# A change to a kernel

A Trainium2 kernel in Tile. Each change is traced through the code before it is run; then its result is given, and at the end why.

## The inputs

From the reference program:

~~~python
D_MODEL = 1024
BATCH = 1
SEQ = 256
DEPTH = 2
GRID_W = 64
CTX_LEN = 256
HEAD_DIM = 64
ATTN_WIDTH = D_MODEL // 2
N_HEADS = ATTN_WIDTH // HEAD_DIM
N_KV_HEADS = N_HEADS // 4
GQA_GROUP = N_HEADS // N_KV_HEADS
KV_WIDTH = N_KV_HEADS * HEAD_DIM
ROPE_PAIRS = HEAD_DIM // 4
ROPE_THETA = 10000.0
Q_BLOCK = 128
ATTN_SCALE = HEAD_DIM ** -0.5
LRU_WIDTH = D_MODEL // 4
LRU_BLOCKS = 4
LRU_BLOCK = LRU_WIDTH // LRU_BLOCKS
LRU_CONV_W = 4
LRU_PAD = (2, 1)
LRU_C = 8.0
SC_WIDTH = D_MODEL // 4
SC_CONV_W = 3
SC_PAD = (1, 1)
MIX_WIDTH = ATTN_WIDTH + LRU_WIDTH + SC_WIDTH
IN_WIDTH = ATTN_WIDTH + 2 * KV_WIDTH + 2 * LRU_WIDTH + 3 * SC_WIDTH
D_FF = (8 * D_MODEL // 3 + 127) // 128 * 128
N_MOD = 9
EPS = 1e-6
kernel_name = 'hymba_style_diffusion_hybrid_block'
_drawn_inputs = setup_inputs
def setup_inputs(seed: int = 0) -> dict:
    key = jax.random.key(seed)
    ks = jax.random.split(key, 24)
    f32 = jnp.float32
    def nrm(k, shape, scale):
        return jax.random.normal(k, shape, f32) * scale
    a_pow = jax.random.uniform(ks[18], (DEPTH, 2, LRU_WIDTH), f32, 0.9, 0.999)
    a_base = a_pow ** (1.0 / LRU_C)
    return {
        'x': nrm(ks[0], (BATCH, SEQ, D_MODEL), 1.0),
        'c': nrm(ks[1], (BATCH, D_MODEL), 1.0),
        'ctx': nrm(ks[2], (BATCH, CTX_LEN, D_MODEL), 1.0),
        'c_ctx': nrm(ks[3], (D_MODEL,), 1.0),
        'w_mod': nrm(ks[4], (DEPTH, D_MODEL, N_MOD * D_MODEL), 0.5 * D_MODEL ** -0.5),
        'b_mod': nrm(ks[5], (DEPTH, N_MOD * D_MODEL), 0.02),
        'norm_g': 1.0 + nrm(ks[6], (DEPTH, 3, D_MODEL), 0.02),
        'w_ffn_in': nrm(ks[7], (DEPTH, 2, D_MODEL, 2 * D_FF), D_MODEL ** -0.5),
        'w_ffn_out': nrm(ks[8], (DEPTH, 2, D_FF, D_MODEL), D_FF ** -0.5),
        'w_in': nrm(ks[9], (DEPTH, D_MODEL, IN_WIDTH), D_MODEL ** -0.5),
        'q_norm_g': 1.0 + nrm(ks[10], (DEPTH, HEAD_DIM), 0.02),
        'k_norm_g': 1.0 + nrm(ks[11], (DEPTH, HEAD_DIM), 0.02),
        'lru_conv_w': nrm(ks[12], (DEPTH, LRU_CONV_W, LRU_WIDTH), LRU_CONV_W ** -0.5),
        'lru_conv_b': nrm(ks[13], (DEPTH, LRU_WIDTH), 0.02),
        'lru_wa': nrm(ks[14], (DEPTH, 2, LRU_BLOCKS, LRU_BLOCK, LRU_BLOCK), LRU_BLOCK ** -0.5),
        'lru_ba': nrm(ks[15], (DEPTH, 2, LRU_WIDTH), 0.02),
        'lru_wx': nrm(ks[16], (DEPTH, 2, LRU_BLOCKS, LRU_BLOCK, LRU_BLOCK), LRU_BLOCK ** -0.5),
        'lru_bx': nrm(ks[17], (DEPTH, 2, LRU_WIDTH), 0.02),
        'lru_lambda': jnp.log(a_base) - jnp.log1p(-a_base),
        'sc_conv_w': nrm(ks[19], (DEPTH, SC_CONV_W, SC_WIDTH), SC_CONV_W ** -0.5),
        'sc_conv_b': nrm(ks[20], (DEPTH, SC_WIDTH), 0.02),
        'grp_norm_g': 1.0 + nrm(ks[21], (DEPTH, MIX_WIDTH), 0.02),
        'w_out': nrm(ks[22], (DEPTH, MIX_WIDTH, D_MODEL), MIX_WIDTH ** -0.5),
        'final_norm_g': 1.0 + nrm(ks[23], (D_MODEL,), 0.02),
    }
def setup_inputs(seed=0):
    import zlib
    import numpy as np
    out = dict(_drawn_inputs(seed))
    spreads = {}
    factors = {'norm_g': 4.97,
     'q_norm_g': 8.0,
     'k_norm_g': 8.0,
     'lru_conv_b': 3.232,
     'lru_ba': 23.888,
     'lru_bx': 8.0,
     'sc_conv_b': 64.0,
     'grp_norm_g': 5.916,
     'final_norm_g': 8.427}
    for name, (base, spread) in spreads.items():
        noise = np.random.default_rng([zlib.crc32(name.encode()), seed]).standard_normal(out[name].shape)
        drawn = base * np.exp(spread * noise) if base else spread * noise
        out[name] = __import__('jax').numpy.asarray(drawn.astype(out[name].dtype))
    for name, factor in factors.items():
        out[name] = (out[name] * factor).astype(out[name].dtype)
    return out
~~~

## The kernel

This version passes the check below. Parts that the changes do not touch are left out, as marked.

~~~python
from contextlib import ExitStack
import numpy as np
import concourse.bass as bass
import concourse.tile as tile
from concourse import mybir
from concourse._compat import with_exitstack
F32 = mybir.dt.float32
F32R = mybir.dt.float32r
BF16 = mybir.dt.bfloat16
AF = mybir.ActivationFunctionType
OP = mybir.AluOpType
AX = mybir.AxisListType
DEPTH, D, KD, SEQ, CTX = 2, 1024, 8, 256, 256
NT = SEQ + CTX
DFF, MF, HALF = 2816, 22, 11
HD, NH, NKV = 64, 8, 2
EPS = 1e-6
NEG = -0.5
CS, XS = (0, CTX), (CTX, NT)
RAWB, NTP, NF = 4, 49, 3
P_BMOD, P_NG, P_GRP, P_FIN = 0, 144, 192, 208
P_LCW, P_LCB, P_SCW, P_SCB = 216, 232, 236, 248
P_BA, P_BX, P_LAM, NPAR = 252, 260, 268, 276
def spread(ws, ms, skip=0):
    out, done = list(ws[:skip]), 0
    ws = ws[skip:]
    for i, w in enumerate(ws):
        out.append(w)
        want = (i + 1) * len(ms) // len(ws)
        out += ms[done:want]
        done = want
    return out
def mods(l, *which):
    return [("m", l, m, t) for m in which for t in range(8)]
def ffn_units(l, f):
    u = []
    for hf in range(2):
        for m in range(hf * HALF, (hf + 1) * HALF):
            u += [("wi", l, f, m, 0), ("wi", l, f, m, 1)]
        u += [("wo", l, f, hf, i) for i in range(HALF)]
    return u
def mix_units(l):
    u = [("mi", l, c) for c in (768, 896, 1024, 1152)]
    u += [("kv", l, i) for i in range(2)] + [("q", l, i) for i in range(4)]
    u += [("mi", l, c) for c in (1536, 1792, 1280, 1664, 1920, 1408)]
    u += [("mo", l, p, m) for p in range(2) for m in range(4)]
    return u
HEAD0 = 8
def plan():
    first = [("m", 0, m, t) for t in range(8) for m in (1, 0)]
    p = spread(ffn_units(0, 0), mods(0, 2, 3, 4, 5, 6, 7), HEAD0 + 2)
    p = first[:2] + p[:HEAD0] + first[2:] + p[HEAD0:]
    p += mix_units(0)
    p += spread(ffn_units(0, 1), mods(0, 8) + mods(1, 0, 1, 2, 3, 4), 6)
    p += spread(ffn_units(1, 0), mods(1, 5, 6, 7, 8), 6)
    p += mix_units(1)
    p += ffn_units(1, 1)
    return p
@with_exitstack
def hybrid_block_kernel(ctx: ExitStack, tc, wpk, xin, pp, cc, qkg, rope, lruw, ident, out):
    nc = tc.nc
    PLAN = plan()
    WPOS = [i for i, u in enumerate(PLAN) if u[0] != "m"]
    const = ctx.enter_context(tc.tile_pool(name="const", bufs=1))
    wp = ctx.enter_context(tc.tile_pool(name="wp", bufs=5))
    tp = ctx.enter_context(tc.tile_pool(name="tp", bufs=NTP))
    psum = ctx.enter_context(tc.tile_pool(name="psum", bufs=8, space=bass.MemoryType.PSUM))
    act, vec = nc.scalar.activation, nc.vector
    stt, tt, ts = vec.scalar_tensor_tensor, vec.tensor_tensor, vec.tensor_scalar
    def f(ap):
        return ap.bitcast(F32)
    def bank():
        t = psum.tile([128, 512], F32, tag="p", name="ps")
        return t
    def T(dt=F32, name="t"):
        t = tp.tile([128, 512], dt, tag="t", name=name)
        return t
    def split(hi, lo, src):
        act(hi, src, AF.Copy)
        tt(lo, src, f(hi), OP.subtract)
    def raw4(name):
        r = wp.tile([128, 1024], F32, tag="raw", name=name, bufs=RAWB + 3)
        return r
    raws = {}
    nxt_dma = [0]
    def dma_to(i):
        while nxt_dma[0] <= min(i, len(PLAN) - 1):
            j = nxt_dma[0]
            r = raw4("raw")
            nc.sync.dma_start(r, wpk[j])
            raws[j] = r
            nxt_dma[0] += 1
    CB = {}
    def load_cb():
        for v in range(2):
            CB[v] = raw4("cb")
            nc.sync.dma_start(CB[v], cc[v].partition_broadcast(128))
            act(CB[v], CB[v], AF.Silu)
    xT = const.tile([128, KD, NT], F32)
    pps = const.tile([128, NPAR], F32)
    load_cb()
    nc.scalar.dma_start(xT[:, 0:4], xin[:, 0:4])
    nc.scalar.dma_start(xT[:, 4:8], xin[:, 4:8])
    nc.scalar.dma_start(pps, pp)
    dma_to(RAWB - 1)
    idf = const.tile([128, 128], F32)
    nc.scalar.dma_start(idf, ident)
    qkb = const.tile([128, DEPTH, 2, HD], F32)
    nc.scalar.dma_start(qkb, qkg.partition_broadcast(128))
    rp = const.tile([128, 2, 2, HD], F32)
    nc.scalar.dma_start(rp, rope)
    idr = const.tile([128, 128], F32R)
    act(idr, idf, AF.Copy)
    eps = const.tile([128, 1], F32)
    vec.memset(eps, EPS)
    tiny = const.tile([128, 1], F32)
    vec.memset(tiny, 1e-30)
    ones = {}
    for n in (1024, 512, 256):
        t = const.tile([128, 128], F32, name=f"ones{n}")
        vec.memset(t, 1.0 / n)
        ones[n] = t
    vp = const.tile([128, 4, NKV, 2, 192], F32R, name="vp")
    modT = const.tile([128, DEPTH, 72, 2], F32)
    ngn = const.tile([128, DEPTH, 3, 8], F32)
    ts(ngn, pps[:, P_NG:P_NG + 48].rearrange("p (l n k) -> p l n k", l=2, n=3), NEG, None, op0=OP.mult)
    grn = const.tile([128, DEPTH, 8], F32)
    ts(grn, pps[:, P_GRP:P_GRP + 16].rearrange("p (l k) -> p l k", l=2), NEG, None, op0=OP.mult)
    fin = const.tile([128, 8], F32)
    ts(fin, pps[:, P_FIN:P_FIN + 8], NEG, None, op0=OP.mult)
    sph = const.tile([128, 8], F32)
    hb = const.tile([128, 16], F32)
    def lru_consts():
        lam = pps[:, P_LAM:P_LAM + 8]
        e_, s_, s2, q_, m_ = (const.tile([128, 8], F32, name=f"spt{i}") for i in range(5))
        act(e_, lam, AF.Abs)
        act(e_, e_, AF.Exp, scale=-1.0)
        ts(s_, e_, 2.0, None, op0=OP.add)
        vec.reciprocal(s_, s_)
        tt(s_, s_, e_, OP.mult)
        tt(s2, s_, s_, OP.mult)
        ts(q_, s2, 1.0 / 17, 1.0 / 15, op0=OP.mult, op1=OP.add)
        for n in (13, 11, 9, 7, 5, 3, 1):
            tt(q_, q_, s2, OP.mult)
            ts(q_, q_, 1.0 / n, None, op0=OP.add)
        tt(q_, q_, s_, OP.mult)
        ts(m_, lam, -1.0, 0.0, op0=OP.mult, op1=OP.max)
        stt(sph, q_, 2.0, m_, op0=OP.mult, op1=OP.add)
        ts(sph, sph, -4.0, None, op0=OP.mult)
        ts(hb, pps[:, P_BA:P_BA + 16], 0.5, None, op0=OP.mult)
    def rope_tables(l):
        r = T(name="rt").rearrange("p (a b c d) -> p a b c d", a=2, b=2, c=2)
        for s in range(2):
            g = qkb[:, l, s, :]
            gv = g.rearrange("p (a h i) -> p a h i", a=2, h=2)
            for j in range(2):
                tt(r[:, 0, s, j, :], rp[:, 0, j, :], g, OP.mult)
                for h in range(2):
                    dst = r[:, 1, s, j, :].rearrange("p (a h i) -> p a h i", a=2, h=2)
                    src = rp[:, 1, j, :].rearrange("p (a h i) -> p a h i", a=2, h=2)
                    tt(dst[:, :, h], src[:, :, h], gv[:, :, 1 - h], OP.mult)
        return r
    def mod_col(l, m, t, v):
        return modT[:, l, m * 8 + t, v:v + 1]
    def mod_unit(l, m, t, raw):
        for v in range(2):
            junk = tp.tile([128, 1024], BF16, tag="t", name="junk")
            stt(junk, raw, 1.0, CB[v], op0=OP.mult, op1=OP.mult, accum_out=mod_col(l, m, t, v))
        if l == 0 and m < 2:
            ks = slice(t, t + 1)
        elif t == 7:
            ks = slice(0, 8)
        else:
            return
        n = ks.stop - ks.start
        mv = modT[:, l, m * 8 + ks.start:m * 8 + ks.stop, :]
        c = P_BMOD + l * 72 + m * 8
        b = pps[:, c + ks.start:c + ks.stop]
        tt(mv, mv, b[:, :, None].to_broadcast([128, n, 2]), OP.add)
        if m in (1, 4, 7):
            g = ngn[:, l, m // 3, ks]
            stt(mv, mv, 1.0, g[:, :, None].to_broadcast([128, n, 2]), op0=OP.add, op1=OP.mult)
        elif m in (2, 8):
            ts(mv, mv, 0.5, None, op0=OP.mult)
    ready = {}
    nxt = [0]
    def advance(i):
        while nxt[0] <= min(i, len(PLAN) - 1):
            j = nxt[0]
            u = PLAN[j]
            r = raws.pop(j)
            if u[0] == "m":
                mod_unit(u[1], u[2], u[3], r)
            elif j < WPOS[HEAD0]:
                parts = [(T(F32R, "w0h"), T(F32R, "w0l")) for _ in range(2)]
                for p, (hi, lo) in enumerate(parts):
                    split(hi, lo, r[:, p * 512:(p + 1) * 512])
                ready[j] = [tuple(x[:, i * 128:(i + 1) * 128] for x in p) for p in parts for i in range(4)]
            else:
                hi = wp.tile([128, 1024], F32R, tag="hi", name="hi")
                lo = wp.tile([128, 1024], F32R, tag="lo", name="lo")
                split(hi, lo, r)
                if u[0] in ("kv", "q"):
                    ready[j] = (hi, lo)
                else:
                    ready[j] = [(hi[:, i * 128:(i + 1) * 128], lo[:, i * 128:(i + 1) * 128]) for i in range(8)]
            nxt[0] += 1
            dma_to(j + RAWB)
    nw = [0]
    def get(key, ahead=2):
        n = nw[0]
        assert PLAN[WPOS[n]] == key, (PLAN[WPOS[n]], key)
        advance(WPOS[min(n + ahead, len(WPOS) - 1)])
        nw[0] += 1
        return ready.pop(WPOS[n])
    def mm3(ps, w, x, first, last):
        (wh, wl), (xh, xl) = w, x
        nc.tensor.matmul(ps, wh, xh, start=first, stop=False)
        nc.tensor.matmul(ps, wh, xl, start=False, stop=False)
        nc.tensor.matmul(ps, wl, xh, start=False, stop=last)
    def vof(cols):
        return [(s, v) for s, v in ((CS, 0), (XS, 1)) if cols[0] <= s[0] and s[1] <= cols[1]]
    class Ssq:
        def __init__(self, n, late=0):
            self.left, self.late = {}, late
            self.n = n
            self.acc = T(name="acc")
            self.loose = {}
        def add(self, src, cols):
            a, b = cols
            i = self.left.get(cols, 0)
            if i == 0:
                for c, v in list(self.left.items()):
                    if c[0] <= a and b <= c[1]:
                        i = v
            self.left[cols] = i + 1
            if i == 0:
                act(self.acc[:, a:b], src, AF.Square)
                return
            sq = T(name="sq")
            act(sq[:, a:b], src, AF.Square)
            if i >= self.n - self.late:
                self.loose.setdefault(cols, []).append(sq)
            else:
                tt(self.acc[:, a:b], self.acc[:, a:b], sq[:, a:b], OP.add)
        def sums(self, cols):
            out = [self.acc]
            for c, v in self.loose.items():
                if c[0] <= cols[0] and cols[1] <= c[1]:
                    out += v
            return out
    def rstd_m2(ssq, n, cols):
        a, b = cols
        st = bank()
        parts = ssq.sums(cols)
        for i, x in enumerate(parts):
            nc.tensor.matmul(st[:, a:b], ones[n], x[:, a:b], start=i == 0, stop=i == len(parts) - 1)
        r0, r1 = T(name="r0"), T(name="r1")
        act(r1[:, a:b], st[:, a:b], AF.Ln, bias=eps)
        act(r0[:, a:b], r1[:, a:b], AF.Exp, scale=-0.5)
        tt(r1[:, a:b], r0[:, a:b], r0[:, a:b], OP.mult)
        stt(r1[:, a:b], st[:, a:b], EPS, r1[:, a:b], op0=OP.add, op1=OP.mult)
        stt(r0[:, a:b], r1[:, a:b], -3.0, r0[:, a:b], op0=OP.add, op1=OP.mult)
        return r0
    FULL, PARTS = (0, NT), [CS, XS]
    LNEXP = "natural_log_exp_and_others"
    ACC = {}
    class Ada:
        def __init__(self, l, n):
            self.l, self.n = l, n
            self.h = [(T(F32R, "hh"), T(F32R, "hl")) for _ in range(KD)]
            self.rs = {}
        def stat(self, cols):
            rs = rstd_m2(ACC[0], D, cols)
            for s, v in vof(cols):
                self.rs[v] = rs
        def make(self, k, cols):
            l, n = self.l, self.n
            hh, hl = self.h[k]
            t = T(name="ht")
            for (a, b), v in vof(cols):
                stt(t[:, a:b], xT[:, k, a:b], mod_col(l, 3 * n + 1, k, v), self.rs[v][:, a:b], op0=OP.mult, op1=OP.mult)
                act(hh[:, a:b], t[:, a:b], AF.Identity, bias=mod_col(l, 3 * n, k, v))
                stt(hl[:, a:b], t[:, a:b], mod_col(l, 3 * n, k, v), f(hh[:, a:b]), op0=OP.add, op1=OP.subtract)
        def at(self, k, cols):
            return [x[:, cols[0]:cols[1]] for x in self.h[k]]
    def residual(l, m, k, ps, cols):
        for (a, b), v in vof(cols):
            stt(xT[:, k, a:b], ps[:, a:b], mod_col(l, m, k, v), xT[:, k, a:b], op0=OP.mult, op1=OP.add)
    def square(k, cols):
        ACC[0].add(xT[:, k, cols[0]:cols[1]], cols)
    def head(h, units, parts, hook=None):
        for cols in parts:
            h.stat(cols)
        ps = [bank() for _ in units]
        for cols in parts:
            a, b = cols
            for k in range(KD):
                if hook:
                    hook(k)
                h.make(k, cols)
                for i, (u, need) in enumerate(units):
                    if cols[0] < need:
                        continue
                    mm3(ps[i][:, a:b], u[k], h.at(k, cols), k == 0, k == KD - 1)
        return ps
    def ffn(l, w, cols, parts, nh, hook=None):
        a, b = cols
        n = 0 if w == 0 else 2
        h = Ada(l, n)
        last_silu = None
        for hf in range(2):
            g = []
            for i in range(HALF):
                m = hf * HALF + i
                if hf == 0 and i < nh:
                    if i == 0:
                        us = [(get(("wi", l, w, j // 2, j % 2), 0 if hook else 2), 0) for j in range(2 * nh)]
                        hps = head(h, us, parts, hook)
                    pg, pu = hps[2 * i], hps[2 * i + 1]
                else:
                    pg, pu = bank(), bank()
                    for s, p in enumerate((pg, pu)):
                        u = get(("wi", l, w, m, s))
                        for k in range(KD):
                            mm3(p[:, a:b], u[k], h.at(k, cols), k == 0, k == KD - 1)
                gf = T(name="gf")
                last_silu = act(gf[:, a:b], pg[:, a:b], AF.Silu).ins
                tt(gf[:, a:b], gf[:, a:b], pu[:, a:b], OP.mult)
                gh, gl = T(F32R, "gh"), T(F32R, "gl")
                split(gh[:, a:b], gl[:, a:b], gf[:, a:b])
                g.append((gh, gl))
            if hf == 1:
                with tc.issue_after(last_silu):
                    nc.scalar.preload_act_table_set(LNEXP)
                ACC[0] = Ssq(8, 2 if cols == FULL else 1)
            tiles = []
            nu = 0
            if hf == 0 or cols != FULL:
                passes = [(range(8), [cols])]
            else:
                passes = [(range(6), [cols]), (range(6, 8), PARTS)]
            for mos, cps in passes:
                for cp in cps:
                    for mo in mos:
                        po = bank()
                        for k in range(HALF):
                            while mo * HALF + k >= len(tiles):
                                tiles += get(("wo", l, w, hf, nu))
                                nu += 1
                            gk = [x[:, cp[0]:cp[1]] for x in g[k]]
                            mm3(po[:, cp[0]:cp[1]], tiles[mo * HALF + k], gk, k == 0, k == HALF - 1)
                        residual(l, 3 * n + 2, mo, po, cp)
                        if hf == 1:
                            square(mo, cp)
    def mixer(l, last):
        oc = XS if last else (0, NT)
        a0 = oc[0]
        ns = 1 if last else 2
        qt0 = 2 if last else 0
        parts = [CS, XS]
        def sv(t):
            return t.rearrange("p (s c) -> p s c", s=2)
        def par(c):
            return pps[:, c:c + 1]
        h = Ada(l, 1)
        lw = raw4("lw")
        nc.sync.dma_start(lw, lruw[l].rearrange("p a b -> p (a b)"))
        us = [(get(("mi", l, c)), 0 if c < 1024 else a0) for c in (768, 896, 1024, 1152)]
        hps = head(h, us, parts)
        ucs, gels = [], []
        for ct in range(2):
            up = tp.tile([128, 2, 260], F32, tag="up", name="up", bufs=2)
# ... lines 374 to 383 left out
        for ct in range(2):
# ... lines 385 to 387 left out
            act(gel, pg, AF.Square)
            ts(gel, gel, 0.044715, 1.0, op0=OP.mult, op1=OP.add)
            tt(gel, gel, pg, OP.mult)
            tanhs.append(act(gel, gel, AF.Tanh, scale=0.7978845608028654).ins)
            stt(gel, gel, 1.0, pg, op0=OP.add, op1=OP.mult)
            gels.append(gel)
        pk = [bank() for _ in range(4)]
        for i in range(2):
            u = [x.rearrange("p (k c) -> p k c", k=4) for x in get(("kv", l, i))]
            for k in range(4):
                for t in range(4):
                    kk = 4 * i + k
                    mm3(pk[t][:, 0:256], h.at(kk, (t * 128, t * 128 + 128)), (u[0][:, k], u[1][:, k]), kk == 0, kk == 7)
        krow = T(name="krow").rearrange("p (t d) -> p t d", t=4)
        for t in range(4):
            act(krow[:, t, :], pk[t][:, 0:128], AF.Copy)
            v = vp[:, t, :, 0, 64:128]
            src = pk[t][:, 128:256].rearrange("p (s d) -> p s d", s=2)
            act(v, src, AF.Copy)
            tt(vp[:, t, :, 1, 64:128], src, f(v), OP.subtract)
        hsum = []
        for ct in range(2):
            hd = []
            uc = ucs[ct]
            for d in range(2):
                th = []
                for z in range(2):
                    ps = bank()
                    c = d * 4 + z * 2 + ct
                    nc.tensor.matmul(ps, lw[:, c * 128:(c + 1) * 128], uc, start=True, stop=True)
# ... lines 418 to 423 left out
                tl = T(name="tl")
                act(tl, th[0], AF.Tanh, scale=spc, bias=spc)
                tanhs.append(act(th[0], th[0], AF.Exp, scale=spc, bias=spc).ins)
                a2 = T(name="a2")
                act(a2, th[0], AF.Square)
                stt(a2, a2, 1.0, tl, op0=OP.add, op1=OP.mult)
                hd.append((th, tl, a2))
            hsum.append(hd)
        with ExitStack() as es:
            for t in tanhs:
                es.enter_context(tc.issue_after(t))
            nc.scalar.preload_act_table_set(LNEXP)
            for ct in range(2):
                for d in range(2):
                    a2 = hsum[ct][d][2]
                    act(a2, a2, AF.Ln, scale=-0.25, bias=tiny)
                    act(a2, a2, AF.Exp, scale=0.5)
        for ct in range(2):
            uc = ucs[ct]
# ... lines 443 to 454 left out
            stt(uc[:, a0:], uc[:, a0:], 0.5, gels[ct], op0=OP.mult, op1=OP.mult)
        pq = {t: bank() for t in range(qt0, 4)}
        for i in range(4):
            u = [x.rearrange("p (k c) -> p k c", k=2) for x in get(("q", l, i))]
            for k in range(2):
                for t in range(qt0, 4):
                    kk = 2 * i + k
                    mm3(pq[t], h.at(kk, (t * 128, t * 128 + 128)), (u[0][:, k], u[1][:, k]), kk == 0, kk == 7)
        def head_rstd(sq, shape, scale):
            r, x, y = (const.tile(shape, F32, tag=f"hr{shape[2]}{i}", name="hr") for i in range(3))
            vec.tensor_reduce(r, sq, axis=AX.X, op=OP.add)
            ts(r, r, 1.0 / HD, EPS, op0=OP.mult, op1=OP.add)
            with ExitStack() as es:
                for t in tanhs:
                    es.enter_context(tc.issue_after(t))
                act(x, r, AF.Ln)
                act(x, x, AF.Exp, scale=-0.5)
            tt(y, x, x, OP.mult)
            tt(y, y, r, OP.mult)
            ts(y, y, -0.5, 1.5, op0=OP.mult, op1=OP.add)
            stt(r, y, scale, x, op0=OP.mult, op1=OP.mult)
            return r
        def rotate(ps, rs, n, s, t):
            w = n * 64
            qn = T(name="qn")[:, 0:w].rearrange("p (h d) -> p h d", d=64)
            tt(qn, ps.rearrange("p (h d) -> p h d", d=64), rs[:, :, None].to_broadcast([128, n, 64]), OP.mult)
            o = T(name="qo")[:, 0:w].rearrange("p (h d) -> p h d", d=64)
            if t < 2:
                tt(o, qn, qkb[:, l, s, :][:, None, :].to_broadcast([128, n, 64]), OP.mult)
                return o
            q2 = T(name="q2")[:, 0:w].rearrange("p (h d) -> p h d", d=64)
            tt(o, qn, rt[:, 0, s, t - 2, :][:, None, :].to_broadcast([128, n, 64]), OP.mult)
            qv = qn.rearrange("p h (a z i) -> p h a z i", a=2, z=2)
            q2v = q2.rearrange("p h (a z i) -> p h a z i", a=2, z=2)
            rv = rt[:, 1, s, t - 2, :].rearrange("p (a z i) -> p a z i", a=2, z=2)
            for z in range(2):
                tt(q2v[:, :, :, z], qv[:, :, :, 1 - z], rv[:, None, :, z].to_broadcast([128, n, 2, 16]), OP.mult)
            tt(o, o, q2, OP.add)
            return o
# ... lines 494 to 496 left out
        sq = T(name="sq").rearrange("p (t d) -> p t d", t=4)
        act(sq, krow, AF.Square)
        ks = head_rstd(sq.rearrange("p t (h d) -> p t h d", d=64), [128, 4, 2], 1.0)
# ... lines 500 to 503 left out
        for kv in range(NKV):
            for z in range(2):
                ps = bank()
                for t in range(4):
                    nc.tensor.transpose(ps[:, t * 128:(t + 1) * 128].bitcast(F32R),
                                        kr[t][:, kv, z].rearrange("p a d -> p (a d)"), idr)
                kt = T(F32R, "kT")
                act(kt, ps, AF.Copy)
                kT.append(kt)
        qr = {}
        for t in range(qt0, 4):
            sq = T(name="sq")
            act(sq, pq[t], AF.Square)
            qs = head_rstd(sq.rearrange("p (o h d) -> p o h d", o=1, d=64), [128, 1, 8], float(HD) ** -0.5)
            o = rotate(pq[t], qs[:, 0], NH, 0, t)
            for hf in range(2):
                rr = T(F32R, "qr").rearrange("p (h z d) -> p h z d", h=4, z=2)
                split(rr[:, :, 0], rr[:, :, 1], o[:, hf * 4:hf * 4 + 4])
                qr[t, hf] = rr
        def proj(c):
            u = get(("mi", l, c))
            ps = bank()
            for k in range(KD):
                mm3(ps[:, a0:], u[k], h.at(k, oc), k == 0, k == KD - 1)
            return ps
        sc, scs = [], {}
        def sc_step(ct, i):
# ... lines 531 to 534 left out
            elif i == 1:
                pss = proj(1792 + 128 * ct)
                pd = tp.tile([128, 2, 260], F32, tag="up", name="pd", bufs=2)
# ... lines 538 to 560 left out
        mg = [(T(F32R, "mh"), T(F32R, "ml")) for _ in range(KD)]
        def softmax(s, hd):
            kv = hd // 4
            P = []
            for g in ([(0, 1)] if s == 0 else [(2,), (3,)]):
                n = len(g)
                w = 512 // n
                nb = const.tile([128, 2], F32, tag="nb", name="nb", bufs=8)[:, 0:n]
                sm = const.tile([128, 2], F32, tag="sm", name="sm", bufs=8)[:, 0:n]
                p, ps = T(name="P"), bank()
                for j, t in enumerate(g):
                    for z in range(2):
                        nc.tensor.matmul(ps[:, j * w:(j + 1) * w], qT[hd][:, t * 128:(t + 1) * 128],
                                         kT[2 * kv + z][:, 0:w], start=z == 0, stop=z == 1)
                vec.tensor_reduce(nb, ps.rearrange("p (j c) -> p j c", j=n), axis=AX.X, op=OP.max, negate=True)
                for j in range(n):
                    act(p[:, j * w:(j + 1) * w], ps[:, j * w:(j + 1) * w], AF.Exp, bias=nb[:, j:j + 1],
                        accum_out=sm[:, j:j + 1])
                vec.reciprocal(sm, sm)
                for j in range(n):
                    pj = p[:, j * w:(j + 1) * w]
                    ts(pj, pj, sm[:, j:j + 1], None, op0=OP.mult)
                    P.append(pj)
            return P
        outs = {0: [], 1: []}
        ssq = {}
        pts = {}
        def values(s, hd, P):
            cols = parts[s]
            nk = 2 if s == 0 else 4
            hp, e, kv = hd // 2, hd % 2, hd // 4
            for k0 in range(0, nk, 2):
# ... lines 593 to 624 left out
        def merge(ts_, n, k0):
            q = Ssq(2, 1)
            for p in ts_:
                q.add(p[:, a0:], oc)
            rs = rstd_m2(q, n, oc)
            for i, p in enumerate(ts_):
                k = k0 + i
                stt(p[:, a0:], p[:, a0:], grn[:, l, k:k + 1], rs[:, a0:], op0=OP.mult, op1=OP.mult)
                split(mg[k][0][:, a0:], mg[k][1][:, a0:], p[:, a0:])
        wos = {}
        def out_part(m):
            if m % 2 == 0:
                wos[0] = get(("mo", l, 0, m // 2))
            ps = bank()
            for k in range(4):
                mm3(ps[:, a0:], wos[0][4 * (m % 2) + k], [x[:, a0:] for x in mg[4 + k]], k == 0, k == 3)
            residual(l, 5, m, ps, oc)
# ... lines 642 to 647 left out
        for i, it in enumerate(items):
            P = nxt_p
            if i + 1 < len(items):
                nxt_p = softmax(*items[i + 1])
            values(*it, P)
            want = (i + 1) * len(fill) // len(items)
            for x in fill[done:want]:
                x()
            done = want
        ACC[0] = Ssq(8, 2)
        u = [get(("mo", l, 1, i)) for i in range(4)]
        for cols in parts[1 if last else 0:]:
            a, b = cols
            for m in range(8):
                ps = bank()
                for k in range(4):
                    mm3(ps[:, a:b], u[m // 2][4 * (m % 2) + k], [x[:, a:b] for x in mg[k]], k == 0, k == 3)
                residual(l, 5, m, ps, cols)
                square(m, cols)
    vp_zero = const.tile([128, 64], F32)
    vec.memset(vp_zero, 0.0)
    for z in (0, 128):
        act(vp[:, :, :, :, z:z + 64].rearrange("p a b c d -> p (a b c) d"),
            vp_zero[:, None, :].to_broadcast([128, 16, 64]), AF.Copy)
    ACC[0] = Ssq(8, 7)
    nc.scalar.preload_act_table_set(LNEXP)
    for k in range(KD):
        square(k, FULL)
    ffn(0, 0, FULL, [FULL], HEAD0 // 2, lambda k: advance(PLAN.index(("m", 0, 0, k))))
    lru_consts()
    mixer(0, False)
    load_cb()
    ffn(0, 1, FULL, PARTS, 2)
    ffn(1, 0, FULL, PARTS, 2)
    mixer(1, True)
    ffn(1, 1, XS, [XS], 2)
    rs = rstd_m2(ACC[0], D, XS)
    for k in range(KD):
        y = T(name="y")
        stt(y[:, 256:], xT[:, k, 256:], fin[:, k:k + 1], rs[:, 256:], op0=OP.mult, op1=OP.mult)
        nc.sync.dma_start(out[:, k, :], y[:, 256:])
def _pack(i):
    f32 = np.float32
    wi, wo, win, wout, wmod = (np.asarray(i[n]) for n in ("w_ffn_in", "w_ffn_out", "w_in", "w_out", "w_mod"))
    P = plan()
    wpk = np.empty((len(P), 128, 1024), f32)
    def kt(a):
        return a.reshape(-1, 128, a.shape[1]).transpose(1, 0, 2)
    for j, u in enumerate(P):
        l = u[1]
        if u[0] == "m":
            c = u[2] * 1024 + u[3] * 128
            wpk[j] = wmod[l][:, c:c + 128].T
        elif u[0] == "wi":
            c = u[4] * DFF + u[3] * 128
            wpk[j].reshape(128, 8, 128)[:] = kt(wi[l, u[2]][:, c:c + 128])
        elif u[0] == "wo":
            for t in range(8):
                mo, k = divmod(u[4] * 8 + t, HALF)
                k += u[3] * HALF
                wpk[j][:, t * 128:(t + 1) * 128] = wo[l, u[2]][k * 128:(k + 1) * 128, mo * 128:(mo + 1) * 128]
# ... lines 709 to 718 left out
    def feat(a):
        a = np.asarray(a)
        return a.reshape(-1, 128).T
    pp = np.concatenate([feat(i[n]) for n in (
        "b_mod", "norm_g", "grp_norm_g", "final_norm_g", "lru_conv_w", "lru_conv_b",
        "sc_conv_w", "sc_conv_b", "lru_ba", "lru_bx", "lru_lambda")], axis=1)
    x = np.concatenate([np.asarray(i["ctx"])[0], np.asarray(i["x"])[0]], axis=0)
    xin = np.ascontiguousarray(x.T.reshape(8, 128, NT).transpose(1, 0, 2))
    cc = np.stack([np.asarray(i["c_ctx"]), np.asarray(i["c"])[0]])
    qkg = np.stack([np.asarray(i["q_norm_g"]), np.asarray(i["k_norm_g"])], axis=1)
    lw = np.zeros((DEPTH, 128, 8, 128), f32)
    wa, wx = np.asarray(i["lru_wa"]), np.asarray(i["lru_wx"])
    for l in range(DEPTH):
        for d in range(2):
            for z, w in enumerate((wa, wx)):
                for ct in range(2):
                    for s in range(2):
# ... lines 736 to 738 left out
    c = np.tile(np.arange(64), rows).astype(f32)
    inv = (f32(10000.0) ** (-np.arange(16, dtype=f32) / f32(16))).astype(f32)
    ang = np.stack([r[:, None] * inv, c[:, None] * inv], axis=1)
    cos, sin = np.cos(ang), np.sin(ang)
    ct_ = np.stack([cos, cos], axis=2).reshape(SEQ, HD)
    st_ = np.stack([-sin, sin], axis=2).reshape(SEQ, HD)
    rope = np.stack([ct_, st_]).reshape(2, 2, 128, HD).transpose(2, 0, 1, 3).astype(f32)
    return dict(wpk=wpk, xin=xin, pp=pp, cc=cc, qkg=qkg, rope=rope, lruw=lw, ident=np.eye(128, dtype=f32))
def kernel(**inputs):
    import concourse.bacc as _bacc
    import concourse.tile as _tile
    from concourse.bass_utils import run_bass_kernel_spmd as _run
    nc = _bacc.Bacc("TRN2", target_bir_lowering=False, num_devices=1)
    arrays, args = {}, []
    for name, a in _pack(inputs).items():
        a = np.ascontiguousarray(a)
        arrays[f"in_{name}_dram"] = a
        args.append(nc.dram_tensor(f"in_{name}_dram", a.shape, mybir.dt.from_np(a.dtype), kind="ExternalInput").ap())
    args.append(nc.dram_tensor("out_0_dram", (128, KD, SEQ), F32, kind="ExternalOutput").ap())
    with _tile.TileContext(nc) as tc:
        hybrid_block_kernel(tc, *args)
    r = _run(nc, [arrays], core_ids=[0])
    y = np.asarray(r.results[0]["out_0_dram"])
    return np.ascontiguousarray(y.transpose(2, 1, 0).reshape(1, SEQ, D))
~~~

## The check

Each version is built for the chip and then run in the instruction-level simulator with its race detector on. The run must end, and the outputs must be finite and agree with the reference within bounds. A version can fail by a data race, a semaphore race, a deadlock, NaN or inf, wrong values, a read of memory that it has not written, or a refusal by the build. The simulator fills memory that was never written with NaN and refuses most reads of bytes that still belong to an earlier tile. Tile gives a tile its slot at its first write; tiles of one tag take their slots in the order in which the code first writes them, while other ready work may be reordered; a deadlock over slots is found when the kernel is built.

## Change 1, to the kernel above

~~~diff
--- before.py
+++ after.py
@@ -17,7 +17,7 @@
 EPS = 1e-6
 NEG = -0.5
 CS, XS = (0, CTX), (CTX, NT)
-RAWB, NTP, NF = 4, 49, 3
+RAWB, NTP, NF, HSTAT, ACTN = 4, 48, 5, 4, 1
 P_BMOD, P_NG, P_GRP, P_FIN = 0, 144, 192, 208
 P_LCW, P_LCB, P_SCW, P_SCB = 216, 232, 236, 248
 P_BA, P_BX, P_LAM, NPAR = 252, 260, 268, 276
@@ -46,10 +46,11 @@
     u += [("mo", l, p, m) for p in range(2) for m in range(4)]
     return u
 HEAD0 = 8
+KORD = (4, 5, 6, 7, 0, 1, 2, 3)
 def plan():
-    first = [("m", 0, m, t) for t in range(8) for m in (1, 0)]
     p = spread(ffn_units(0, 0), mods(0, 2, 3, 4, 5, 6, 7), HEAD0 + 2)
-    p = first[:2] + p[:HEAD0] + first[2:] + p[HEAD0:]
+    first = [("m", 0, m, t) for t in range(4) for m in (1, 0)]
+    p = [("p", 0, m, i) for m in (1, 0) for i in range(4)] + p[:HEAD0] + first + p[HEAD0:]
     p += mix_units(0)
     p += spread(ffn_units(0, 1), mods(0, 8) + mods(1, 0, 1, 2, 3, 4), 6)
     p += spread(ffn_units(1, 0), mods(1, 5, 6, 7, 8), 6)
@@ -57,10 +58,10 @@
     p += ffn_units(1, 1)
     return p
 @with_exitstack
-def hybrid_block_kernel(ctx: ExitStack, tc, wpk, xin, pp, cc, qkg, rope, lruw, ident, out):
+def hybrid_block_kernel(ctx: ExitStack, tc, wpk, xin, pp, cc, cct, qkg, rope, lruw, ident, out):
     nc = tc.nc
     PLAN = plan()
-    WPOS = [i for i, u in enumerate(PLAN) if u[0] != "m"]
+    WPOS = [i for i, u in enumerate(PLAN) if u[0] not in "mp"]
     const = ctx.enter_context(tc.tile_pool(name="const", bufs=1))
     wp = ctx.enter_context(tc.tile_pool(name="wp", bufs=5))
     tp = ctx.enter_context(tc.tile_pool(name="tp", bufs=NTP))
@@ -90,21 +91,37 @@
             nc.sync.dma_start(r, wpk[j])
             raws[j] = r
             nxt_dma[0] += 1
+    LNEXP = "natural_log_exp_and_others"
     CB = {}
     def load_cb():
         for v in range(2):
             CB[v] = raw4("cb")
             nc.sync.dma_start(CB[v], cc[v].partition_broadcast(128))
             act(CB[v], CB[v], AF.Silu)
+    def first_cb():
+        for v in range(2):
+            for j in range(2):
+                ps = bank()
+                nc.tensor.matmul(ps, ones[1024][0:1, :], crow[2 * v + j][0:1, :], start=True, stop=True)
+                act(CB[v][:, j * 512:(j + 1) * 512], ps, AF.Copy, scale=1024.0)
     xT = const.tile([128, KD, NT], F32)
     pps = const.tile([128, NPAR], F32)
-    load_cb()
-    nc.scalar.dma_start(xT[:, 0:4], xin[:, 0:4])
-    nc.scalar.dma_start(xT[:, 4:8], xin[:, 4:8])
+    idf = const.tile([128, 128], F32)
+    ccT = const.tile([128, KD, 2], F32)
+    nc.scalar.dma_start(ccT, cct)
+    crow = [T(name="crow") for _ in range(4)]
+    for j in range(4):
+        nc.scalar.dma_start(crow[j][0:1, :], cc[j // 2, j % 2 * 512:j % 2 * 512 + 512].unsqueeze(0))
     nc.scalar.dma_start(pps, pp)
-    dma_to(RAWB - 1)
-    idf = const.tile([128, 128], F32)
     nc.scalar.dma_start(idf, ident)
+    act(ccT, ccT, AF.Silu)
+    for r in crow:
+        act(r[0:1, :], r[0:1, :], AF.Silu)
+    CB.update({v: raw4("cb") for v in range(2)})
+    dma_to(3)
+    nc.sync.dma_start(xT[:, 4:8], xin[:, 4:8])
+    nc.sync.dma_start(xT[:, 0:4], xin[:, 0:4])
+    nc.scalar.preload_act_table_set(LNEXP)
     qkb = const.tile([128, DEPTH, 2, HD], F32)
     nc.scalar.dma_start(qkb, qkg.partition_broadcast(128))
     rp = const.tile([128, 2, 2, HD], F32)
@@ -167,16 +184,29 @@
             junk = tp.tile([128, 1024], BF16, tag="t", name="junk")
             stt(junk, raw, 1.0, CB[v], op0=OP.mult, op1=OP.mult, accum_out=mod_col(l, m, t, v))
         if l == 0 and m < 2:
-            ks = slice(t, t + 1)
+            mod_finish(l, m, slice(t, t + 1))
         elif t == 7:
-            ks = slice(0, 8)
-        else:
-            return
+            mod_finish(l, m, slice(0, 8))
+    mp = {}
+    def mod_products(m, i, raw):
+        if i == 0:
+            mp[m] = bank()
+        for j in range(2):
+            nc.tensor.matmul(mp[m][0:2, :], ccT[:, 2 * i + j, :], raw[:, j * 512:(j + 1) * 512],
+                             start=i + j == 0, stop=i + j == 4)
+        if i == 3:
+            row = T(name="modrow")
+            act(row[0:2, :], mp[m][0:2, :], AF.Copy)
+            pt = bank()
+            for t in range(4):
+                nc.tensor.transpose(pt[:, 2 * t:2 * t + 2], row[0:2, t * 128:(t + 1) * 128], idf[0:2, 0:2])
+            mod_finish(0, m, slice(4, 8), pt[:, 0:8].rearrange("p (t v) -> p t v", v=2))
+    def mod_finish(l, m, ks, src=None):
         n = ks.stop - ks.start
         mv = modT[:, l, m * 8 + ks.start:m * 8 + ks.stop, :]
         c = P_BMOD + l * 72 + m * 8
         b = pps[:, c + ks.start:c + ks.stop]
-        tt(mv, mv, b[:, :, None].to_broadcast([128, n, 2]), OP.add)
+        tt(mv, mv if src is None else src, b[:, :, None].to_broadcast([128, n, 2]), OP.add)
         if m in (1, 4, 7):
             g = ngn[:, l, m // 3, ks]
             stt(mv, mv, 1.0, g[:, :, None].to_broadcast([128, n, 2]), op0=OP.add, op1=OP.mult)
@@ -191,7 +221,9 @@
             r = raws.pop(j)
             if u[0] == "m":
                 mod_unit(u[1], u[2], u[3], r)
-            elif j < WPOS[HEAD0]:
+            elif u[0] == "p":
+                mod_products(u[2], u[3], r)
+            elif WPOS[4] <= j < WPOS[HEAD0]:
                 parts = [(T(F32R, "w0h"), T(F32R, "w0l")) for _ in range(2)]
                 for p, (hi, lo) in enumerate(parts):
                     split(hi, lo, r[:, p * 512:(p + 1) * 512])
@@ -263,8 +295,8 @@
         stt(r0[:, a:b], r1[:, a:b], -3.0, r0[:, a:b], op0=OP.add, op1=OP.mult)
         return r0
     FULL, PARTS = (0, NT), [CS, XS]
-    LNEXP = "natural_log_exp_and_others"
     ACC = {}
+    DEFER = {}
     class Ada:
         def __init__(self, l, n):
             self.l, self.n = l, n
@@ -290,19 +322,31 @@
     def square(k, cols):
         ACC[0].add(xT[:, k, cols[0]:cols[1]], cols)
     def head(h, units, parts, hook=None):
-        for cols in parts:
-            h.stat(cols)
+        order = KORD if hook else range(KD)
+        late = DEFER.pop(0, [])
+        for x in late[:1]:
+            x()
+        if hook:
+            h.rs = {0: first_stat, 1: first_stat}
+        else:
+            h.stat(parts[0])
+        for x in late[1:]:
+            x()
         ps = [bank() for _ in units]
-        for cols in parts:
+        for j, cols in enumerate(parts):
             a, b = cols
-            for k in range(KD):
+            for i, k in enumerate(order):
+                if i == HSTAT and j + 1 < len(parts):
+                    h.stat(parts[j + 1])
                 if hook:
                     hook(k)
                 h.make(k, cols)
-                for i, (u, need) in enumerate(units):
+                for q, (p, (u, need)) in enumerate(zip(ps, units)):
                     if cols[0] < need:
                         continue
-                    mm3(ps[i][:, a:b], u[k], h.at(k, cols), k == 0, k == KD - 1)
+                    if hook and i == 0:
+                        units[q] = u, need = get(u, int(q + 1 < len(units))), need
+                    mm3(p[:, a:b], u[k], h.at(k, cols), i == 0, i == KD - 1)
         return ps
     def ffn(l, w, cols, parts, nh, hook=None):
         a, b = cols
@@ -315,7 +359,8 @@
                 m = hf * HALF + i
                 if hf == 0 and i < nh:
                     if i == 0:
-                        us = [(get(("wi", l, w, j // 2, j % 2), 0 if hook else 2), 0) for j in range(2 * nh)]
+                        us = [("wi", l, w, j // 2, j % 2) for j in range(2 * nh)]
+                        us = [(u if hook else get(u), 0) for u in us]
                         hps = head(h, us, parts, hook)
                     pg, pu = hps[2 * i], hps[2 * i + 1]
                 else:
@@ -336,23 +381,27 @@
                 ACC[0] = Ssq(8, 2 if cols == FULL else 1)
             tiles = []
             nu = 0
+            def out_tile(mo, cp):
+                nonlocal nu
+                po = bank()
+                for k in range(HALF):
+                    while mo * HALF + k >= len(tiles):
+                        tiles.extend(get(("wo", l, w, hf, nu)))
+                        nu += 1
+                    gk = [x[:, cp[0]:cp[1]] for x in g[k]]
+                    mm3(po[:, cp[0]:cp[1]], tiles[mo * HALF + k], gk, k == 0, k == HALF - 1)
+                residual(l, 3 * n + 2, mo, po, cp)
+                if hf == 1:
+                    square(mo, cp)
             if hf == 0 or cols != FULL:
-                passes = [(range(8), [cols])]
+                for mo in range(8):
+                    out_tile(mo, cols)
             else:
-                passes = [(range(6), [cols]), (range(6, 8), PARTS)]
-            for mos, cps in passes:
-                for cp in cps:
-                    for mo in mos:
-                        po = bank()
-                        for k in range(HALF):
-                            while mo * HALF + k >= len(tiles):
-                                tiles += get(("wo", l, w, hf, nu))
-                                nu += 1
-                            gk = [x[:, cp[0]:cp[1]] for x in g[k]]
-                            mm3(po[:, cp[0]:cp[1]], tiles[mo * HALF + k], gk, k == 0, k == HALF - 1)
-                        residual(l, 3 * n + 2, mo, po, cp)
-                        if hf == 1:
-                            square(mo, cp)
+                for mo in range(6):
+                    out_tile(mo, cols)
+                for mo in (6, 7):
+                    out_tile(mo, CS)
+                DEFER[0] = [lambda mo=mo: out_tile(mo, XS) for mo in (6, 7)]
     def mixer(l, last):
         oc = XS if last else (0, NT)
         a0 = oc[0]
@@ -392,19 +441,13 @@
             stt(gel, gel, 1.0, pg, op0=OP.add, op1=OP.mult)
             gels.append(gel)
         pk = [bank() for _ in range(4)]
-        for i in range(2):
+        def kv_part(i):
             u = [x.rearrange("p (k c) -> p k c", k=4) for x in get(("kv", l, i))]
             for k in range(4):
                 for t in range(4):
                     kk = 4 * i + k
                     mm3(pk[t][:, 0:256], h.at(kk, (t * 128, t * 128 + 128)), (u[0][:, k], u[1][:, k]), kk == 0, kk == 7)
-        krow = T(name="krow").rearrange("p (t d) -> p t d", t=4)
-        for t in range(4):
-            act(krow[:, t, :], pk[t][:, 0:128], AF.Copy)
-            v = vp[:, t, :, 0, 64:128]
-            src = pk[t][:, 128:256].rearrange("p (s d) -> p s d", s=2)
-            act(v, src, AF.Copy)
-            tt(vp[:, t, :, 1, 64:128], src, f(v), OP.subtract)
+        kv_part(0)
         hsum = []
         for ct in range(2):
             hd = []
@@ -429,6 +472,14 @@
                 stt(a2, a2, 1.0, tl, op0=OP.add, op1=OP.mult)
                 hd.append((th, tl, a2))
             hsum.append(hd)
+        kv_part(1)
+        krow = T(name="krow").rearrange("p (t d) -> p t d", t=4)
+        for t in range(4):
+            act(krow[:, t, :], pk[t][:, 0:128], AF.Copy)
+            v = vp[:, t, :, 0, 64:128]
+            src = pk[t][:, 128:256].rearrange("p (s d) -> p s d", s=2)
+            act(v, src, AF.Copy)
+            tt(vp[:, t, :, 1, 64:128], src, f(v), OP.subtract)
         with ExitStack() as es:
             for t in tanhs:
                 es.enter_context(tc.issue_after(t))
@@ -460,8 +511,8 @@
                 for t in range(qt0, 4):
                     kk = 2 * i + k
                     mm3(pq[t], h.at(kk, (t * 128, t * 128 + 128)), (u[0][:, k], u[1][:, k]), kk == 0, kk == 7)
-        def head_rstd(sq, shape, scale):
-            r, x, y = (const.tile(shape, F32, tag=f"hr{shape[2]}{i}", name="hr") for i in range(3))
+        def head_rstd(sq, shape, scale, t=0):
+            r, x, y = (const.tile(shape, F32, tag=f"hr{shape[2]}{i}{t}", name="hr") for i in range(3))
             vec.tensor_reduce(r, sq, axis=AX.X, op=OP.add)
             ts(r, r, 1.0 / HD, EPS, op0=OP.mult, op1=OP.add)
             with ExitStack() as es:
@@ -476,8 +527,10 @@
             return r
         def rotate(ps, rs, n, s, t):
             w = n * 64
-            qn = T(name="qn")[:, 0:w].rearrange("p (h d) -> p h d", d=64)
-            tt(qn, ps.rearrange("p (h d) -> p h d", d=64), rs[:, :, None].to_broadcast([128, n, 64]), OP.mult)
+            qn = ps.rearrange("p (h d) -> p h d", d=64)
+            if rs is not None:
+                qn = T(name="qn")[:, 0:w].rearrange("p (h d) -> p h d", d=64)
+                tt(qn, ps.rearrange("p (h d) -> p h d", d=64), rs[:, :, None].to_broadcast([128, n, 64]), OP.mult)
             o = T(name="qo")[:, 0:w].rearrange("p (h d) -> p h d", d=64)
             if t < 2:
                 tt(o, qn, qkb[:, l, s, :][:, None, :].to_broadcast([128, n, 64]), OP.mult)
@@ -510,16 +563,16 @@
                 kt = T(F32R, "kT")
                 act(kt, ps, AF.Copy)
                 kT.append(kt)
-        qr = {}
+        qr, qs = {}, {}
         for t in range(qt0, 4):
             sq = T(name="sq")
             act(sq, pq[t], AF.Square)
-            qs = head_rstd(sq.rearrange("p (o h d) -> p o h d", o=1, d=64), [128, 1, 8], float(HD) ** -0.5)
-            o = rotate(pq[t], qs[:, 0], NH, 0, t)
+            o = rotate(pq[t], None, NH, 0, t)
             for hf in range(2):
                 rr = T(F32R, "qr").rearrange("p (h z d) -> p h z d", h=4, z=2)
                 split(rr[:, :, 0], rr[:, :, 1], o[:, hf * 4:hf * 4 + 4])
                 qr[t, hf] = rr
+            qs[t] = head_rstd(sq.rearrange("p (o h d) -> p o h d", o=1, d=64), [128, 1, 8], float(HD) ** -0.5, t)
         def proj(c):
             u = get(("mi", l, c))
             ps = bank()
@@ -573,13 +626,18 @@
                         nc.tensor.matmul(ps[:, j * w:(j + 1) * w], qT[hd][:, t * 128:(t + 1) * 128],
                                          kT[2 * kv + z][:, 0:w], start=z == 0, stop=z == 1)
                 vec.tensor_reduce(nb, ps.rearrange("p (j c) -> p j c", j=n), axis=AX.X, op=OP.max, negate=True)
-                for j in range(n):
-                    act(p[:, j * w:(j + 1) * w], ps[:, j * w:(j + 1) * w], AF.Exp, bias=nb[:, j:j + 1],
+                for j, t in enumerate(g):
+                    r = qs[t][:, 0, hd:hd + 1]
+                    tt(nb[:, j:j + 1], nb[:, j:j + 1], r, OP.mult)
+                    act(p[:, j * w:(j + 1) * w], ps[:, j * w:(j + 1) * w], AF.Exp, scale=r, bias=nb[:, j:j + 1],
                         accum_out=sm[:, j:j + 1])
                 vec.reciprocal(sm, sm)
                 for j in range(n):
                     pj = p[:, j * w:(j + 1) * w]
-                    ts(pj, pj, sm[:, j:j + 1], None, op0=OP.mult)
+                    if last and ACTN:
+                        act(pj, pj, AF.Copy, scale=sm[:, j:j + 1])
+                    else:
+                        ts(pj, pj, sm[:, j:j + 1], None, op0=OP.mult)
                     P.append(pj)
             return P
         outs = {0: [], 1: []}
@@ -656,24 +714,37 @@
             done = want
         ACC[0] = Ssq(8, 2)
         u = [get(("mo", l, 1, i)) for i in range(4)]
-        for cols in parts[1 if last else 0:]:
+        def out_attn(m, cols):
             a, b = cols
+            ps = bank()
+            for k in range(4):
+                mm3(ps[:, a:b], u[m // 2][4 * (m % 2) + k], [x[:, a:b] for x in mg[k]], k == 0, k == 3)
+            residual(l, 5, m, ps, cols)
+            square(m, cols)
+        if last:
             for m in range(8):
-                ps = bank()
-                for k in range(4):
-                    mm3(ps[:, a:b], u[m // 2][4 * (m % 2) + k], [x[:, a:b] for x in mg[k]], k == 0, k == 3)
-                residual(l, 5, m, ps, cols)
-                square(m, cols)
+                out_attn(m, XS)
+        else:
+            for m in range(8):
+                out_attn(m, CS)
+            DEFER[0] = [lambda: [out_attn(m, XS) for m in range(3)], lambda: [out_attn(m, XS) for m in range(3, 8)]]
     vp_zero = const.tile([128, 64], F32)
     vec.memset(vp_zero, 0.0)
     for z in (0, 128):
         act(vp[:, :, :, :, z:z + 64].rearrange("p a b c d -> p (a b c) d"),
             vp_zero[:, None, :].to_broadcast([128, 16, 64]), AF.Copy)
-    ACC[0] = Ssq(8, 7)
-    nc.scalar.preload_act_table_set(LNEXP)
-    for k in range(KD):
+    ACC[0] = Ssq(8, 2)
+    for k in KORD:
         square(k, FULL)
-    ffn(0, 0, FULL, [FULL], HEAD0 // 2, lambda k: advance(PLAN.index(("m", 0, 0, k))))
+    advance(3)
+    first_stat = rstd_m2(ACC[0], D, FULL)
+    advance(7)
+    def first_hook(k):
+        if k == KORD[1]:
+            first_cb()
+        if k < 4:
+            advance(PLAN.index(("m", 0, 0, k)))
+    ffn(0, 0, FULL, [FULL], HEAD0 // 2, first_hook)
     lru_consts()
     mixer(0, False)
     load_cb()
@@ -695,7 +766,9 @@
         return a.reshape(-1, 128, a.shape[1]).transpose(1, 0, 2)
     for j, u in enumerate(P):
         l = u[1]
-        if u[0] == "m":
+        if u[0] == "p":
+            wpk[j].reshape(128, 2, 512)[:] = kt(wmod[0][u[3] * 256:(u[3] + 1) * 256, u[2] * 1024 + 512:u[2] * 1024 + 1024])
+        elif u[0] == "m":
             c = u[2] * 1024 + u[3] * 128
             wpk[j] = wmod[l][:, c:c + 128].T
         elif u[0] == "wi":
@@ -725,6 +798,7 @@
     x = np.concatenate([np.asarray(i["ctx"])[0], np.asarray(i["x"])[0]], axis=0)
     xin = np.ascontiguousarray(x.T.reshape(8, 128, NT).transpose(1, 0, 2))
     cc = np.stack([np.asarray(i["c_ctx"]), np.asarray(i["c"])[0]])
+    cct = cc.reshape(2, 8, 128).transpose(2, 1, 0)
     qkg = np.stack([np.asarray(i["q_norm_g"]), np.asarray(i["k_norm_g"])], axis=1)
     lw = np.zeros((DEPTH, 128, 8, 128), f32)
     wa, wx = np.asarray(i["lru_wa"]), np.asarray(i["lru_wx"])
@@ -743,7 +817,7 @@
     ct_ = np.stack([cos, cos], axis=2).reshape(SEQ, HD)
     st_ = np.stack([-sin, sin], axis=2).reshape(SEQ, HD)
     rope = np.stack([ct_, st_]).reshape(2, 2, 128, HD).transpose(2, 0, 1, 3).astype(f32)
-    return dict(wpk=wpk, xin=xin, pp=pp, cc=cc, qkg=qkg, rope=rope, lruw=lw, ident=np.eye(128, dtype=f32))
+    return dict(wpk=wpk, xin=xin, pp=pp, cc=cc, cct=cct, qkg=qkg, rope=rope, lruw=lw, ident=np.eye(128, dtype=f32))
 def kernel(**inputs):
     import concourse.bacc as _bacc
     import concourse.tile as _tile
~~~

### Trace

1. Hunks in order.
- Constants: `NTP` 49 to 48; `HSTAT` and `ACTN` are new. `KORD` puts k=4..7 before 0..3.
- `plan()`: eight "p" units lead, then eight `wi` units, then eight "m" units for t=0..3. `WPOS` skips "m" and "p".
- Prologue: a `crow` row path and `first_cb` (bank, K=1 matmul, copy into `CB`) replace the first `load_cb()`; `ccT` is new; the x loads move to sync.
- `mod_products` and `mod_finish`: PSUM rows, transposes, `modT` for t=4..7.
- `advance`: the units at `WPOS[4]` to `WPOS[7]` split into tag "t" tiles, earlier ones into "hi"/"lo".
- `head`: deferred work, `first_stat`, a stat at `HSTAT`, `get` inside the first k.
- `ffn`, `mixer`: `out_tile`, `out_attn`, `DEFER`, `kv_part`.
- Attention: the q rstd moves into the Exp scale; `head_rstd` tags gain `t`.
- Main body: `ACC`, `advance(3)`, `first_stat`, `advance(7)`, `first_hook`. `_pack`: "p" units and `cct`.

2. Unit classes. Does `u[0] not in "mp"` drop the wrong units? As substrings, "m" and "p" are in "mp" while "mi", "mo", "kv", "q", "wi" and "wo" are not. So `WPOS[0]` is 8 and `WPOS[7]` is 15, and the "m" units sit at 16..23. `dma_to(3)` loads raws 0..3 and each `advance` step j loads up to j+4, so every `raws.pop(j)` finds its entry.

3. `mod_products`. `start=i + j == 0` holds only at (0,0), and `stop=i + j == 4` only at (3,1). The stationary `ccT[:, 2 * i + j, :]` is 128x2 and the output 2x512, one bank. `_pack` places rows u[3]*256 onward as two k tiles, which matches 2i+j. The transpose takes a 2x128 row to 128x2 in `pt`. Columns 512..1023 are t=4..7, matching `slice(4, 8)`. Legal, and the values agree.

4. `first_cb` arithmetic. `ones[1024][0:1, :]` is 1/1024 and `crow[2 * v + j]` holds SiLU of half a row; the copy scales by 1024, an exact power of two. `CB[v]` is written in both halves before `mod_unit` reads it in code order. The values are right, provided these instructions can run.

5. The slots `first_cb` needs. It calls `ps = bank()` four times, tag "p" of a pool with `bufs=8`. The Trainium skill's PSUM page gives 8 banks of 2 KiB per partition, and each tile here is 512 fp32, one whole bank. How many are held when it runs?
- The first call is `ffn(0, 0, FULL, [FULL], HEAD0 // 2, first_hook)`, so nh=4 and `us` has 2*nh = 8 keys.
- `head` makes `ps = [bank() for _ in units]`: eight tiles.
- Trip i=0, k=4: `first_hook(4)` does nothing, since `KORD[1]` is 5 and 4 is not below 4. `h.make(4, FULL)` runs, then q=0..7 each `get` a unit and `mm3` into `ps[q]` with first true. All eight banks get their first write here. None has a `need` above 0, so none is skipped.
- Trip i=1, k=5: `first_hook(5)` calls `first_cb()`, whose matmul is the ninth outstanding first write of tag "p".

6. Can any of the eight be free by then? The earlier users are the stat bank, two `mp` banks and two `pt` banks; all end at evacuations that precede the head in code and depend on nothing in it. They go first and are released, which leaves eight slots, all taken by `ps`. `ps[q]` is last read in `ffn` by `act(gf[:, a:b], pg[:, a:b], AF.Silu)` or by the multiply with `pu`, after the k loop. Those reads need the accumulation through i=7, k=3.

7. Does the accumulation need `first_cb`? Trip i=4, k=0: the hook does `advance(PLAN.index(("m", 0, 0, 0)))`, which is index 17, running units 16 and 17. `mod_unit` does `stt(junk, raw, 1.0, CB[v], ...)` into `mod_col`. `h.make(0)` reads `mod_col(l, 1, 0, v)` and `mod_col(l, 0, 0, v)`, so `mm3` for k=0 needs `CB`. `CB` is written only by `first_cb` at this point, because the early `load_cb()` is removed. The cycle is: `first_cb` needs a bank, the bank needs `ps[q]` released, `ps[q]` needs the k=0 matmuls, those need `modT`, and that needs `CB` from `first_cb`.

8. Could reordering break it? Tiles of one tag are first written in code order, and the eight `ps` writes precede the `first_cb` write. Those eight depend only on `make(4)`, whose `modT` columns come from the products, and on the unit splits, so nothing holds them behind `first_cb`. Even if `first_cb` were ready early, the order puts it ninth. The passing code had no bank request inside this head: its stat came before the eight banks and `CB` came by DMA.

9. Raw slots, tag "raw", 7 bufs. Before `first_cb`, `advance` has reached 15 and raws 16..19 are loaded; with the two `CB` tiles that is 6 of 7. This closes; the block is PSUM alone.

10. Deferred work. `out_tile` for mo 6 and 7 on XS finds all 88 tiles already fetched by the CS pass, so no `get` is out of order. `hf` and `g` keep their last values. The last weight units stay in their "hi"/"lo" slots while later splits wait, but the deferred matmuls do not depend on those splits, so there is no cycle. `Ssq` gives XS index 6 then 7, both loose, and `stat(XS)` runs at i=4 of CS, after all the deferred squares.

11. Attention. The row scale commutes with the rotation, and r is positive, so r times the negated maximum is the right bias for `scale=r`. `qs[t]` has its own tag per t, so four live scales do not collide. Part of `softmax` and of `values` is left out and is not judged.

12. Weighing. Nothing met earlier at build fails: shapes, names and operands are legal as printed. The ninth bank in the first `head` is wanted on every schedule while eight accumulators wait for its result. The forecast is a deadlock over PSUM slots, found when the kernel is built.

Verdict before the run: it deadlocks (chance of passing: 3 in 100).

### Result

The version deadlocked.

~~~text
DeadlockException: Deadlock detected!
Tile pd_3973 (needed by I-3974, InstMemset from kernel.py::591) is waiting for a slot of tag 'up' of pool 'tp' (bufs=2); all of that tag's slots are held by up_3357, up_3366.
Tile ps_332 (needed by I-333, InstMatmult from kernel.py::105) is waiting for a slot of tag 'p' of pool 'psum' (bufs=8); all of that tag's slots are held by ps_229, ps_230, ps_231, ps_232, ps_233, ps_234, ps_235, ps_236.
If the tiles on a line above must be live at the same time, raise bufs= for their tag or give some of them another tag.
  line 832, in kernel: with _tile.TileContext(nc) as tc:
~~~

## Trying a fix

Steps 5 to 7 found this cycle: ps_332 is the first bank of `first_cb`, and ps_229 to ps_236 are the head's eight accumulators. The `up` line likely follows, since the mixer cannot drain up_3357 and up_3366. The broadcasts must precede the accumulators' first writes, at `KORD[0]`.

~~~diff
--- before.py
+++ after.py
@@ -741,5 +741,5 @@
     advance(7)
     def first_hook(k):
-        if k == KORD[1]:
+        if k == KORD[0]:
             first_cb()
         if k < 4:
~~~

The hook precedes `h.make` and every `mm3` of its trip, so the four broadcast banks are written, copied out and released before the eight accumulators need theirs. Raw tiles 8 to 11 plus two `CB` tiles make six of seven slots. Later heads hold four banks while `stat` asks for one, and `pk` leaves four for the LRU matmuls. Slots around the deferred work, and mixer lines left out, are the remaining risk. Chance of passing: 83 in 100.

The patched version passed the check.

The pass confirms that the one moved call was enough, and that the `up` line went with it; the patched version was not run on a chip. The patch cures the fault for the check. It gives up placing the broadcast matmuls behind the k=4 matmuls. "must precede" is too strong: fewer accumulators would also leave banks free, and `first_cb()` could equally stand after `advance(7)`. The four broadcast banks also need not all be released before any accumulator takes a bank: some accumulators can take free banks meanwhile. It is enough that the broadcasts and their copies wait for no accumulator. No run tested the change's other hunks alone.

## Why change 1 failed

Tile gives a tile its slot at its first write, and tiles of one tag take slots in the order in which the code first writes them; both come from the check's statement. A request placed behind live accumulators that hold every slot of its tag can be served only if at least one of them can finish without its result. Before the change nothing in this head asked for a bank after its accumulators' first writes, and `CB` came by DMA without PSUM.

On a chip. The build stops while the instructions are being ordered, so no program exists and nothing reaches a chip.

The trace in hindsight. The forecast was right, and steps 5 to 7 decided it. Their counts hold on recounting, as do units 16 and 17 at k=0, the 88 output tiles, the raw use of 6 of 7, and the XS squares at index 6 and 7. One remark proves false: step 11 says that part of `softmax` is left out, but `softmax` is printed whole. Of the two functions it names, only `values` has lines left out. The slip does not touch the forecast. The trace did not foresee the `up` line. The patched version keeps `first_cb` inside the head, in its first trip, and its pass shows no fault, in the simulator and for these inputs, in `DEFER`, the late query scale and `mod_products`.

To carry over. When a change puts a PSUM request inside a loop whose accumulators are already live, count the accumulators against the pool's `bufs`, and check whether their completion depends on the new request's result.
